# Slot pacing of the depthwise-convolution taps on the Scalar and Vector engines, with the lane runner and the padding step

A Trainium2 kernel in raw Bass, reviewed for correctness before it was run.

## The reference

~~~python
import jax, jax.numpy as jnp
from jax import lax
import numpy as np
import math
D_MODEL = 2048
BATCH = 1
SEQ = 256
DEPTH = 1
CHUNK = 64
D_CONV = 1024
CONV_WIDTH = 31
N_HEADS = 16
HEAD_DIM = 64
D_ATTN = N_HEADS * HEAD_DIM
IDX_HEADS = 16
IDX_DIM = 64
TOPK_MAX = 256
Q_BLOCK = 128
N_BRANCH = 2
D_FF = -(-8 * D_MODEL // (3 * 256)) * 256
EPS = 1e-6
SZ_GLU = 2 * D_CONV
SZ_IQ = IDX_HEADS * IDX_DIM
SZ_GATE = N_BRANCH * D_MODEL
OFF_1 = SZ_GLU
OFF_2 = OFF_1 + D_ATTN
OFF_3 = OFF_2 + D_ATTN
OFF_4 = OFF_3 + D_ATTN
OFF_5 = OFF_4 + SZ_IQ
OFF_6 = OFF_5 + IDX_DIM
OFF_7 = OFF_6 + IDX_HEADS
D_IN = OFF_7 + SZ_GATE
def rms_norm(x, g):
    xf = x.astype(jnp.float32)
    y = xf * lax.rsqrt(jnp.mean(xf * xf, axis=-1, keepdims=True) + EPS)
    return (y * g.astype(jnp.float32)).astype(x.dtype)
def layer_norm(x, g, b):
    xf = x.astype(jnp.float32)
    mu = jnp.mean(xf, axis=-1, keepdims=True)
    var = jnp.mean(jnp.square(xf - mu), axis=-1, keepdims=True)
    y = (xf - mu) * lax.rsqrt(var + EPS)
    return (y * g.astype(jnp.float32) + b.astype(jnp.float32)).astype(x.dtype)
def conv_branch(u_glu, w_dw, b_dw, g_ln, b_ln, w_out):
    a, gt = jnp.split(u_glu, 2, axis=-1)
    u = a * jax.nn.sigmoid(gt)
    u = lax.conv_general_dilated(
        u, w_dw[:, None, :], window_strides=(1,),
        padding=[(CONV_WIDTH - 1, 0)],
        dimension_numbers=("NWC", "WIO", "NWC"),
        feature_group_count=D_CONV) + b_dw
    u = jax.nn.silu(layer_norm(u, g_ln, b_ln))
    return u @ w_out
def sparse_attn_branch(q, k, v, q_idx, k_idx, w_idx, w_out):
    B, S = q.shape[0], q.shape[1]
    topk = min(TOPK_MAX, S // 4)
    nblk = S // Q_BLOCK
    qb_all = q.reshape(B, nblk, Q_BLOCK, N_HEADS, HEAD_DIM).transpose(1, 0, 2, 3, 4)
    qi_all = q_idx.reshape(B, nblk, Q_BLOCK, IDX_HEADS, IDX_DIM).transpose(1, 0, 2, 3, 4)
    wi_all = w_idx.reshape(B, nblk, Q_BLOCK, IDX_HEADS).transpose(1, 0, 2, 3)
    k4 = k.reshape(B, S, N_HEADS, HEAD_DIM)
    v4 = v.reshape(B, S, N_HEADS, HEAD_DIM)
    k_idx_f = k_idx.astype(jnp.float32)
    key_chunk = jnp.arange(S) // CHUNK
    idx_scale = (IDX_DIM ** -0.5) * (IDX_HEADS ** -0.5)
    attn_scale = HEAD_DIM ** -0.5
    gather = jax.vmap(lambda t, i: t[i])
    def block(args):
        blk, qb, qib, wb = args
        pos = blk * Q_BLOCK + jnp.arange(Q_BLOCK)
        q_chunk = pos // CHUNK
        admissible = key_chunk[None, :] <= q_chunk[:, None]
        rel = jax.nn.relu(jnp.einsum("bqhd,bsd->bqhs", qib.astype(jnp.float32), k_idx_f))
        score = jnp.einsum("bqhs,bqh->bqs", rel, wb.astype(jnp.float32)) * idx_scale
        score = jnp.where(admissible[None], score, -jnp.inf)
        _, sel = lax.top_k(score, topk)
        valid = key_chunk[sel] <= q_chunk[None, :, None]
        k_sel = gather(k4, sel)
        v_sel = gather(v4, sel)
        logits = jnp.einsum("bqhd,bqkhd->bqhk", qb, k_sel).astype(jnp.float32) * attn_scale
        logits = jnp.where(valid[:, :, None, :], logits, -jnp.inf)
        p = jax.nn.softmax(logits, axis=-1).astype(v4.dtype)
        return jnp.einsum("bqhk,bqkhd->bqhd", p, v_sel)
    out = lax.map(block, (jnp.arange(nblk), qb_all, qi_all, wi_all))
    out = out.transpose(1, 0, 2, 3, 4).reshape(B, S, D_ATTN)
    return out @ w_out
def first_inputs(seed: int = 0) -> dict:
    key = jax.random.key(seed)
    ks = jax.random.split(key, 20)
    f32 = jnp.float32
    def nrm(k, shape, fan_in, gain=1.0):
        return jax.random.normal(k, shape, f32) * (gain * fan_in ** -0.5)
    def ones_noise(k, shape):
        return 1.0 + 0.05 * jax.random.normal(k, shape, f32)
    L = DEPTH
    return {
        "x": jax.random.normal(ks[0], (BATCH, SEQ, D_MODEL), f32),
        "c": jax.random.normal(ks[1], (BATCH, D_MODEL), f32),
        "w_ada": nrm(ks[2], (L, D_MODEL, 6 * D_MODEL), D_MODEL, 0.5),
        "b_ada": 0.02 * jax.random.normal(ks[3], (L, 6 * D_MODEL), f32),
        "g_pre_mix": ones_noise(ks[4], (L, D_MODEL)),
        "w_in": nrm(ks[5], (L, D_MODEL, D_IN), D_MODEL),
        "w_dw": nrm(ks[6], (L, CONV_WIDTH, D_CONV), CONV_WIDTH),
        "b_dw": 0.02 * jax.random.normal(ks[7], (L, D_CONV), f32),
        "g_conv_ln": ones_noise(ks[8], (L, D_CONV)),
        "b_conv_ln": 0.02 * jax.random.normal(ks[9], (L, D_CONV), f32),
        "w_conv_out": nrm(ks[10], (L, D_CONV, D_MODEL), D_CONV),
        "w_attn_out": nrm(ks[11], (L, D_ATTN, D_MODEL), D_ATTN),
        "w_o": nrm(ks[12], (L, D_MODEL, D_MODEL), D_MODEL),
        "g_post_mix": ones_noise(ks[13], (L, D_MODEL)),
        "g_pre_ffn": ones_noise(ks[14], (L, D_MODEL)),
        "w_gate": nrm(ks[15], (L, D_MODEL, D_FF), D_MODEL),
        "w_up": nrm(ks[16], (L, D_MODEL, D_FF), D_MODEL),
        "w_down": nrm(ks[17], (L, D_FF, D_MODEL), D_FF),
        "g_post_ffn": ones_noise(ks[18], (L, D_MODEL)),
    }
def first_block(x, c, w_ada, b_ada, g_pre_mix, w_in, w_dw, b_dw, g_conv_ln, b_conv_ln,
              w_conv_out, w_attn_out, w_o, g_post_mix, g_pre_ffn, w_gate, w_up, w_down,
              g_post_ffn):
    c_act = jax.nn.silu(c)
    for l in range(DEPTH):
        mod = c_act @ w_ada[l] + b_ada[l]
        sh1, sc1, gt1, sh2, sc2, gt2 = jnp.split(mod[:, None, :], 6, axis=-1)
        h = rms_norm(x, g_pre_mix[l]) * (1.0 + sc1) + sh1
        proj = h @ w_in[l]
        u_glu, q, k, v, qi, ki, wi, gates = jnp.split(
            proj, [OFF_1, OFF_2, OFF_3, OFF_4, OFF_5, OFF_6, OFF_7], axis=-1)
        y_conv = conv_branch(u_glu, w_dw[l], b_dw[l], g_conv_ln[l], b_conv_ln[l], w_conv_out[l])
        y_attn = sparse_attn_branch(q, k, v, qi, ki, wi, w_attn_out[l])
        g = jax.nn.sigmoid(gates.astype(jnp.float32)).astype(x.dtype)
        g_conv, g_attn = jnp.split(g, 2, axis=-1)
        mixed = (g_conv * y_conv + g_attn * y_attn) @ w_o[l]
        x = x + gt1 * rms_norm(mixed, g_post_mix[l])
        h = rms_norm(x, g_pre_ffn[l]) * (1.0 + sc2) + sh2
        f = (jax.nn.silu(h @ w_gate[l]) * (h @ w_up[l])) @ w_down[l]
        x = x + gt2 * rms_norm(f, g_post_ffn[l])
    return x
MIX_WIDTH = D_MODEL
ATTN_WIDTH = MIX_WIDTH // 2
CONV_WIDTH_2 = MIX_WIDTH - ATTN_WIDTH
N_HEADS_2 = 8
HEAD_DIM_2 = ATTN_WIDTH // N_HEADS_2
QK_DIM = HEAD_DIM_2 // 2
CONV_K = 3
D_FF_2 = ((8 * D_MODEL + 3 * 256 - 1) // (3 * 256)) * 256
N_BUCKETS = 32
MAX_DISTANCE = 128
NORM_EPS = 1e-6
SUBLN_EPS = 1e-5
IN_COLS = 3 * ATTN_WIDTH + 3 * CONV_WIDTH_2
def rms_norm_2(x, g, eps=NORM_EPS):
    xf = x.astype(jnp.float32)
    y = xf * lax.rsqrt(jnp.mean(xf * xf, axis=-1, keepdims=True) + eps)
    return (y * g.astype(jnp.float32)).astype(x.dtype)
def rel_bucket(dist):
    n = jnp.maximum(dist, 0)
    max_exact = N_BUCKETS // 2
    nf = jnp.maximum(n, max_exact).astype(jnp.float32)
    large = max_exact + (jnp.log(nf / max_exact) / math.log(MAX_DISTANCE / max_exact)
                         * (N_BUCKETS - max_exact)).astype(jnp.int32)
    large = jnp.minimum(large, N_BUCKETS - 1)
    return jnp.where(n < max_exact, n, large)
def diff_attention(q, k, v, lam, rel_bias):
    b, s = q.shape[0], q.shape[1]
    nb = s // Q_BLOCK
    scale = QK_DIM ** -0.5
    k_pos = jnp.arange(s, dtype=jnp.int32)
    q_blocks = q.reshape(b, nb, Q_BLOCK, N_HEADS_2, 2, QK_DIM).transpose(1, 0, 2, 3, 4, 5)
    starts = jnp.arange(nb, dtype=jnp.int32) * Q_BLOCK
    def block(args):
        q_blk, start = args
        q_pos = start + jnp.arange(Q_BLOCK, dtype=jnp.int32)
        dist = q_pos[:, None] - k_pos[None, :]
        bias = jnp.transpose(rel_bias[rel_bucket(dist)], (2, 0, 1)).astype(jnp.float32)
        logits = jnp.einsum('bqhcd,bkhcd->bhcqk', q_blk, k).astype(jnp.float32) * scale
        logits = logits + bias[None, :, None]
        logits = jnp.where(dist >= 0, logits, -jnp.inf)
        p = jax.nn.softmax(logits, axis=-1)
        w = (p[:, :, 0] - lam * p[:, :, 1]).astype(v.dtype)
        return jnp.einsum('bhqk,bkhe->bqhe', w, v)
    o = lax.map(block, (q_blocks, starts))
    return o.transpose(1, 0, 2, 3, 4).reshape(b, s, N_HEADS_2, HEAD_DIM_2)
def short_conv(h, w):
    return lax.conv_general_dilated(
        h, w[:, None, :].astype(h.dtype), window_strides=(1,),
        padding=[(CONV_K - 1, 0)], dimension_numbers=('NWC', 'WIO', 'NWC'),
        feature_group_count=h.shape[-1])
def second_inputs(seed: int = 0) -> dict:
    key = jax.random.key(seed)
    ks = jax.random.split(key, 20)
    f32 = jnp.float32
    nrm = lambda k, shape, s: jax.random.normal(k, shape, f32) * s
    gain = lambda k, shape: 1.0 + 0.05 * jax.random.normal(k, shape, f32)
    return {
        "x": jax.random.normal(ks[0], (BATCH, SEQ, D_MODEL), f32),
        "w_in": nrm(ks[1], (DEPTH, D_MODEL, IN_COLS), D_MODEL ** -0.5),
        "w_out": nrm(ks[2], (DEPTH, MIX_WIDTH, D_MODEL), MIX_WIDTH ** -0.5),
        "lambda_q1": nrm(ks[3], (DEPTH, QK_DIM), 0.1),
        "lambda_k1": nrm(ks[4], (DEPTH, QK_DIM), 0.1),
        "lambda_q2": nrm(ks[5], (DEPTH, QK_DIM), 0.1),
        "lambda_k2": nrm(ks[6], (DEPTH, QK_DIM), 0.1),
        "subln_gain": gain(ks[7], (DEPTH, HEAD_DIM_2)),
        "conv_w": nrm(ks[8], (DEPTH, CONV_K, CONV_WIDTH_2), CONV_K ** -0.5),
        "conv_norm_gain": gain(ks[9], (DEPTH, CONV_WIDTH_2)),
        "rel_bias": nrm(ks[10], (N_BUCKETS, N_HEADS_2), 0.5),
        "w_gate": nrm(ks[11], (DEPTH, D_MODEL, D_FF_2), D_MODEL ** -0.5),
        "w_up": nrm(ks[12], (DEPTH, D_MODEL, D_FF_2), D_MODEL ** -0.5),
        "w_down": nrm(ks[13], (DEPTH, D_FF_2, D_MODEL), D_FF_2 ** -0.5),
        "norm_mix_pre": gain(ks[14], (DEPTH, D_MODEL)),
        "norm_mix_post": gain(ks[15], (DEPTH, D_MODEL)),
        "norm_ffn_pre": gain(ks[16], (DEPTH, D_MODEL)),
        "norm_ffn_post": gain(ks[17], (DEPTH, D_MODEL)),
    }
def second_block(x, w_in, w_out, lambda_q1, lambda_k1, lambda_q2, lambda_k2, subln_gain,
              conv_w, conv_norm_gain, rel_bias, w_gate, w_up, w_down,
              norm_mix_pre, norm_mix_post, norm_ffn_pre, norm_ffn_post):
    b, s, _ = x.shape
    A, C = ATTN_WIDTH, CONV_WIDTH_2
    split_at = [A, 2 * A, 3 * A, 3 * A + C, 3 * A + 2 * C]
    for l in range(DEPTH):
        lambda_init = 0.8 - 0.6 * math.exp(-0.3 * l)
        hn = rms_norm_2(x, norm_mix_pre[l])
        proj = hn @ w_in[l]
        q, k, v, gate_b, gate_c, hc = jnp.split(proj, split_at, axis=-1)
        q = q.reshape(b, s, N_HEADS_2, 2, QK_DIM)
        k = k.reshape(b, s, N_HEADS_2, 2, QK_DIM)
        v = v.reshape(b, s, N_HEADS_2, HEAD_DIM_2)
        lam = (jnp.exp(jnp.sum(lambda_q1[l].astype(jnp.float32) * lambda_k1[l].astype(jnp.float32)))
               - jnp.exp(jnp.sum(lambda_q2[l].astype(jnp.float32) * lambda_k2[l].astype(jnp.float32)))
               + lambda_init)
        a = diff_attention(q, k, v, lam, rel_bias)
        a = rms_norm_2(a, subln_gain[l], SUBLN_EPS) * (1.0 - lambda_init)
        a = a.reshape(b, s, A)
        c = gate_b * short_conv(gate_c * hc, conv_w[l])
        c = rms_norm_2(c, conv_norm_gain[l])
        mix = jnp.concatenate([a, c], axis=-1) @ w_out[l]
        x = x + rms_norm_2(mix, norm_mix_post[l])
        hn = rms_norm_2(x, norm_ffn_pre[l])
        f = (jax.nn.silu(hn @ w_gate[l]) * (hn @ w_up[l])) @ w_down[l]
        x = x + rms_norm_2(f, norm_ffn_post[l])
    return x
def setup_inputs(seed=0):
    out = dict(first_inputs(seed))
    for name, value in second_inputs(seed + 1).items():
        if name != "x":
            out[name + "_2"] = value
    return out
def reference(
    x, c, w_ada, b_ada, g_pre_mix, w_in, w_dw, b_dw, g_conv_ln, b_conv_ln, w_conv_out,
    w_attn_out, w_o, g_post_mix, g_pre_ffn, w_gate, w_up, w_down, g_post_ffn, w_in_2, w_out_2,
    lambda_q1_2, lambda_k1_2, lambda_q2_2, lambda_k2_2, subln_gain_2, conv_w_2,
    conv_norm_gain_2, rel_bias_2, w_gate_2, w_up_2, w_down_2, norm_mix_pre_2, norm_mix_post_2,
    norm_ffn_pre_2, norm_ffn_post_2,
):
    x = first_block(
        x, c, w_ada, b_ada, g_pre_mix, w_in, w_dw, b_dw, g_conv_ln, b_conv_ln, w_conv_out,
        w_attn_out, w_o, g_post_mix, g_pre_ffn, w_gate, w_up, w_down, g_post_ffn,
    )
    return second_block(
        x, w_in_2, w_out_2, lambda_q1_2, lambda_k1_2, lambda_q2_2, lambda_k2_2, subln_gain_2,
        conv_w_2, conv_norm_gain_2, rel_bias_2, w_gate_2, w_up_2, w_down_2, norm_mix_pre_2,
        norm_mix_post_2, norm_ffn_pre_2, norm_ffn_post_2,
    )
_drawn_inputs = setup_inputs
def setup_inputs(seed=0):
    import zlib
    import numpy as np
    out = dict(_drawn_inputs(seed))
    spreads = {}
    factors = {'b_conv_ln': 5.285,
     'g_post_ffn': 2.715,
     'lambda_q2_2': 8.0,
     'lambda_k2_2': 8.0,
     'lambda_q1_2': 8.0,
     'lambda_k1_2': 8.0,
     'subln_gain_2': 2.93}
    for name, (base, spread) in spreads.items():
        noise = np.random.default_rng([zlib.crc32(name.encode()), seed]).standard_normal(out[name].shape)
        drawn = base * np.exp(spread * noise) if base else spread * noise
        out[name] = __import__('jax').numpy.asarray(drawn.astype(out[name].dtype))
    for name, factor in factors.items():
        out[name] = (out[name] * factor).astype(out[name].dtype)
    return out
~~~

## The kernel before

This version deadlocked:

~~~text
DeadlockException: Deadlock detected!
simulate(): machine quiescent with 19 timeline(s) still parked — deadlock:
  core 0 I-1960: parked on SemWait { wait: SyncWait { sync_type: semaphore, id: 150, ant_name: Some("cv_dve"), wait_mode: sem_ge_imm, wait_value: Some(1), wait_reg: None }, receive_overhead_ns: 8 }
  core 0 I-1961: parked on DeviceAcquire { device: Engine { engine: Activation, component: WAIT_STAGE }, role: OTHER, parts: DeviceParts { mask: 65535, mode: 0 } }
  core 0 I-1962: parked on DeviceAcquire { device: Engine { engine: Activation, component: WAIT_STAGE }, role: OTHER, parts: DeviceParts { mask: 65535, mode: 0 } }
  core 0 I-1963: parked on DeviceAcquire { device: Engine { engine: Activation, component: WAIT_STAGE }, role: OTHER, parts: DeviceParts { mask: 65535, mode: 0 } }
  core 0 I-1965: parked on DeviceAcquire { device: Engine { engine: Activation, component: WAIT_STAGE }, role: OTHER, parts: DeviceParts { mask: 65535, mode: 0 } }
  core 0 I-1967: parked on DeviceAcquire { device: Engine { engine: Activation, component: WAIT_STAGE }, role: OTHER, parts: DeviceParts { mask: 65535, mode: 0 } }
  core 0 I-1968: parked on DeviceAcquire { device: Engine { engine: Activation, component: WAIT_STAGE }, role: OTHER, parts: DeviceParts { mask: 65535, mode: 0 } }
  core 0 I-1969: parked on DeviceAcquire { device: Engine { engine: Activation, component: WAIT_STAGE }, role: OTHER, parts: DeviceParts { mask: 65535, mode: 0 } }
[cut]
~~~

Parts that the change does not touch are left out, as marked.

~~~python
from collections import namedtuple
import numpy as np
import concourse.bass as bass
from concourse import mybir
T = 256
D = 2048
KW = 31
FCUT = [(0, 24), (24, 20)]
NRAW = 4
NSPL = 3
AHEAD = 2
ACTK = 24
FIRST = [10, 11, 0, 2, 1, 3, 8, 4, 5, 6]
Unit = namedtuple("Unit", "kind src off kt n tag value")
Piece = namedtuple("Piece", "unit half kt n chunk ks")
def vec_layout():
    at, out = 0, {}
    for name, n in [("g1", 16), ("g2", 16), ("g3", 16), ("g4", 16), ("bdw", 8), ("gln", 8), ("bln", 8),
                    ("cw2", 24), ("cn2", 8), ("sub", 1), ("bada", 96), ("wdw", 8 * KW), ("lam", 256)]:
        out[name] = (at, n)
        at += n
    return out, at
# ... lines 23 to 80 left out
def make_plan():
# ... lines 82 to 106 left out
    for j in range(4):
        p.cols(p.chunk("attn", j, "at", "DVE"), "w_attn_out", j, range(2), 2, 0.75)
    p.here("conv")
    for j in range(4):
        p.cols(p.chunk("conv", j, "ct", "DVE"), "w_conv_out", j, range(2), 2, 0.5)
    p.here("wo")
    for j in range(4):
# ... lines 114 to 136 left out
        for d in range(2):
            ch = p.chunk("out2c", c + d, "ct2", "DVE", st=two[d].st, first=False, apart=c + d == 3)
            p.cols(ch, "w_out_2", c + d, range(2, 4), 4)
    plan_ffn(p, 1, "_2")
    p.here("end")
    return p
def plan_ffn(p, layer, ext):
    for part, (f0, fn) in enumerate(FCUT):
        p.here(f"ffn{layer}{part}")
        for c in range(fn // 4):
            ch = p.chunk("gate", (layer, part, c), f"f{layer}", "ACT")
            p.cols(ch, "w_gate" + ext, f0 // 4 + c, range(4), 4)
            ch = p.chunk("up", (layer, part, c), f"f{layer}", "DVE")
            p.cols(ch, "w_up" + ext, f0 // 4 + c, range(4), 4, 0.25)
        p.here(f"down{layer}{part}")
        for j in range(4):
            ch = p.chunk("down", (layer, part, j), f"a{layer}{part}", "DVE" if part else "ACT")
            p.cols(ch, "w_down" + ext, j, range(f0 // 4, (f0 + fn) // 4), 11, 0.25)
class Steps:
    def __init__(self, nc, name, steps):
        self.sem = nc.alloc_semaphore(name)
        self.value = {s: i + 1 for i, s in enumerate(steps)}
        self.n = 0
    def __call__(self, *step):
        return self.sem, self.value[step if len(step) > 1 else step[0]]
    def one(self, *step):
        self.n += 1
        assert self(*step)[1] == self.n, (step, self.n)
        return self.sem, 1
class Waits:
    def __init__(self, engine):
        self.engine, self.passed = engine, {}
    def wait_ge(self, sem, value):
        if self.passed.get(sem.name, 0) < value:
            self.passed[sem.name] = value
            self.engine.wait_ge(sem, value)
class Lane:
    def __init__(self):
        self.jobs, self.n = [], 0
    def begin(self, slot, job):
        self.n += 1
        self.jobs.append([slot, self.n, job])
    def slot(self, s):
        for job in sorted(j for j in self.jobs if j[0] <= s):
            try:
                job[0] = s + (next(job[2]) or 1)
            except StopIteration:
                self.jobs.remove(job)
def build(nc, A):
    f32 = mybir.dt.float32
    f32r = mybir.dt.float32r
    ALU = mybir.AluOpType
    ACT = mybir.ActivationFunctionType
    AX = mybir.AxisListType
    NEG = -1.0e30
    OUTSIDE = -3.0e38
    TAKEN = -3.4e38
    EPS = 1e-6
    LAM0 = 0.8 - 0.6 * float(np.exp(-0.3 * 0))
    P = make_plan()
    M = P.mark
    NP = len(P.pieces)
    def sb(name, shape, dt=f32):
        return nc.alloc_sbuf_tensor(name, [128] + shape, dt)
    X = sb("X", [2, D])
    raw = [sb(f"raw{i}", [4, 512]) for i in range(NRAW)]
    whi = [sb(f"whi{i}", [1024], f32r) for i in range(NSPL)]
    wlo = [sb(f"wlo{i}", [1024], f32r) for i in range(NSPL)]
    HTh = sb("HTh", [16, T], f32r)
    HTl = sb("HTl", [16, T], f32r)
    GT = sb("GT", [D])
    ident = sb("ident", [128])
    ones = sb("ones", [128])
    vl, nv = vec_layout()
    VECS = sb("VECS", [nv])
    GTC = sb("GTC", [2, 16])
    PR0 = sb("PR0", [4, T])
    MA = sb("MA", [2, 16])
    MB = sb("MB", [2, 16])
    STT = sb("STT", [256])
    LC = sb("LC", [8])
    LS = sb("LS", [16])
    SUMS = sb("SUMS", [60])
    WI = sb("WI", [2, 16])
    P0 = (nc.sbuf_base + 63) // 64 * 64
    def at(name, off, shape, dt=f32):
        return nc.alloc_sbuf_tensor_at(name, [128] + shape, dt, offset=P0 + off)
    qT = at("qT", 0, [8, T])
    kT = at("kT", 8192, [8, T])
    CTh = at("CTh", 0, [8, T], f32r)
    CTl = at("CTl", 8192, [8, T], f32r)
    qiT = at("qiT", 16384, [8, T])
    SS = [at(f"SS{i}", 16384 + 4096 * i, [4, 256]) for i in range(2)]
    VV = at("VV", 24576, [2, 1024])
    GC = at("GC", 16384, [2, D])
    xT = at("xT", 16384, [16, T])
    uT = at("uT", 32768, [8, KW - 1 + T])
    sq = at("sq", 32768, [8, T])
    cv = at("cv", 41984, [8, T])
# ... lines 236 to 238 left out
    SC = at("SC", 67584, [2, T])
    MK = at("MK", 69632, [2, T])
    RB = at("RB", 41984, [8, 128])
    RD = at("RD", 50176, [8, 384])
    O2 = at("O2", 66560, [2, 1024])
    OH = at("OH", 71680, [384])
    PR = [PR0, at("PR1", 71680, [4, T])]
    LAMJ = at("LAMJ", 71680 + 1536, [128])
    PART = [at(f"PART{i}", o, [2, 512]) for i, o in enumerate([32768, 0, 4096, 8192, 12288, 46080])]
# ... lines 248 to 250 left out
    FO = at("FO", 50176, [2, D])
    FO2 = at("FO2", 16384, [2, D])
    GPB = at("GPB", 66560, [D])
    u2T = at("u2T", 32768, [8, 2 + T])
    BT = at("BT", 41984, [8, 256])
    CB = GT
    cv2 = GT[:, :].rearrange("p (c t) -> p c t", c=8)
    MIX = X
    RR = SUMS[:, 56:60]
    assert P0 + 75776 + 2048 * 6 <= nc.sbuf_usable_end
    bank = [nc.alloc_psum_tensor(f"bank{i}", [128, 512], f32) for i in range(8)]
# ... lines 262 to 284 left out
    S = nc.alloc_semaphore
# ... lines 286 to 294 left out
    R = range
# ... lines 296 to 309 left out
    TJ = [(n, t) for n in ("qi0", "qi4", "u0", "u4", "q0", "q4", "k0") for t in R(2)] + ["ki", ("k4", 0), ("k4", 1)]
    tj_pe = steps("tj_pe", TJ)
    tj_act = steps("tj_act", TJ[:14] + ["ki", "wi"] + TJ[15:])
    two_dve = steps("two_dve", [0, 1])
# ... lines 314 to 322 left out
    TAPS = [(j, hf) for j in R(KW) for hf in R(2)]
    ON_ACT = [j % 4 != 3 for j in R(KW)]
    cv_mul = steps("cv_mul", [(j, hf, i) for j, hf in TAPS if ON_ACT[j] for i in R(4)])
    cv_dve = steps("cv_dve", ["pad", *[(j, hf, i) for j, hf in TAPS if j for i in R(1 if ON_ACT[j] else 4)],
                              "mu", "centre", "mean", "inv", "norm", *[("lo", c) for c in R(8)]])
    cv_pe = steps("cv_pe", ["sum", "sqsum"])
# ... lines 329 to 337 left out
    QT = [(q, t) for q in R(4) for t in R(2)]
    TQ = [(q, t) for t in R(2) for q in R(4)]
# ... lines 340 to 368 left out
    dif_dve = [steps(f"dif{t}_dve", [(k, g) for g in R(4) for k in
                                     ("l0", "l1", "l2", "l3", "max", "rec", "lm0", "a0", "w0", "lm1", "a1", "w1")]
                     + ["mean", "inv", "norm", "ev0", "lo0", "ev1", "lo1"]) for t in R(2)]
    c2_dve = steps("c2_dve", ["pad", *[(j, c) for c0 in (0, 4) for j in R(3) for c in R(c0, c0 + 4)], "mean", "inv",
                              *[("norm", c) for c in R(8)], *[("lo", c) for c in R(0, 8, 2)]])
    c2_act = steps("c2_act", ["sq", "root", *[("hi", c) for c in R(0, 8, 2)]])
# ... lines 375 to 378 left out
    def chunk_of(kind, j):
        return next(ch for ch in P.chunks if ch.kind == kind and ch.j == j and ch.last)
    def empty(kind, j, t):
        ch = chunk_of(kind, j)
# ... lines 383 to 395 left out
    XS = {"h": (HTh, HTl), "g0": (HTh, HTl), "f0": (HTh, HTl), "f1": (HTh, HTl), "mix": (HTh, HTl), "at": (ATh, ATl),
# ... lines 397 to 416 left out
            w.wait_ge(*dif_act[1](f"hi{k // 4}"))
        elif x == "ct2":
            w.wait_ge(*c2_act("hi", k // 2 * 2))
        else:
            w.wait_ge(*f_act[int(x[1])](int(x[2]), k // 4, 1))
    def wait_lo(w, x, k):
        if x == "h":
            w.wait_ge(*fh_dve("lo", k))
        elif x == "at":
            w.wait_ge(*att_dve[0]("lo", k // 2))
            w.wait_ge(*att_dve[1]("lo", k // 2))
        elif x == "ct":
            w.wait_ge(*cv_dve("lo", k))
        elif x == "mix":
            w.wait_ge(*mt_dve(k // 4, 1))
        elif x == "f0":
            w.wait_ge(*m_dve("lo", k // 2 * 2))
        elif x == "g0":
            w.wait_ge(*g_dve[1](k))
        elif x == "f1":
            w.wait_ge(*g_dve[2](k))
        elif x == "at2":
            w.wait_ge(*dif_dve[0](f"lo{k // 4}"))
            w.wait_ge(*dif_dve[1](f"lo{k // 4}"))
        elif x == "ct2":
            w.wait_ge(*c2_dve("lo", k // 2 * 2))
        else:
            w.wait_ge(*f_dve[int(x[1])](int(x[2]), k // 4, 1))
    TJ_SRC = {"qi0": (stg[4], stg[5]), "k4": (stg[4], stg[5]), "qi4": (PART[0][:, 0, :], PART[0][:, 1, :]),
              "u0": (PART[1][:, 0, :], PART[1][:, 1, :]), "u4": (PART[3][:, 0, :], PART[3][:, 1, :]),
              "q0": (X[:, 0, cs(0)], X[:, 1, cs(0)]), "q4": (X[:, 0, cs(1)], X[:, 1, cs(1)]),
              "k0": (X[:, 0, cs(2)], X[:, 1, cs(2)])}
    def tj_ready(name, t):
        if name == "qi0":
            return empty("first0", 3, t)
        if name == "k4":
            return empty("k1", 0, t)
        if name in ("u0", "u4"):
            return u_dve(int(name == "u4"), t)
        return empty("part", (3, {"qi4": 1, "q0": 7, "q4": 8, "k0": 9}[name]), t)
    TJ_SLOT = [63, 64, 65, 66, 71, 72, 75, 76, 77, 78, 79, 80, 81, 82, 83, 91, 92]
    SEL0 = M["kiwi"] + 4
    ATT0 = M["kiwi"] + 16
    CONV0 = 78
    SUM0 = 163
    GT_SLOT = [M["conv"] + 6, M["down01"] - 2]
    B0, B1, B2, B3 = M["ffn00"], M["in2"], M["ffn10"], M["end"]
    DIF0 = M["conv2"] - 10
    def part_banks(q):
        return bank[4 + 2 * (q % 2)], bank[5 + 2 * (q % 2)]
    def part_before(n, q):
        return 4 * (q - 2) + 3
    def dif_bank(t, k):
        return {"L0": (7, 6), "L1": (5, 5), "TR": (7, 5), "PV": (7, 6), "OT0": (7, 5), "OT1": (7, 6)}[k][t]
    def rows_of(n, j, t):
        if n == 0:
            return empty("wo", j, t)
        if n == 2:
            return empty("out2c", j, t)
        return times[n](j, t)
    def sync(e):
        w = Waits(e)
        def load(i):
            u = P.units[i]
            if i >= NRAW:
                old = P.units[i - NRAW]
                if old.kind == "mm":
                    p = first_piece[i - NRAW]
                    w.wait_ge(hi_done, p + 2)
                    w.wait_ge(lo_done, p + 2)
                else:
                    w.wait_ge(ada_done, old.value)
            n = u.kt * u.n
            src = A[u.src]
            e.dma_start(flat(i)[:, 0:n], bass.AP(src.tensor, src.offset + u.off, [[n, 128], [1, n]])).then_inc(
                raw_in[i % NRAW], 16)
        for i in R(len(P.units)):
            load(i)
        n = 0
        for t in R(2):
            for q in R(4):
                w.wait_ge(*res_dve[3](q, t))
                e.dma_start(A["out"][tk(t), cs(q)], X[:, t, cs(q)]).then_inc(out_done, 16)
                n += 16
        w.wait_ge(out_done, n)
    first_piece = {}
    for p in R(NP - 1, -1, -1):
        first_piece[P.pieces[p].unit] = p
    def arrived(w, i):
        w.wait_ge(raw_in[i % NRAW], 16 * (i // NRAW + 1))
    def tensor(e):
# ... lines 508 to 586 left out
        def t_job(n):
# ... lines 588 to 590 left out
            if TJ[n] == "ki":
# ... lines 592 to 594 left out
                for t in R(2):
                    i = e.transpose(bank[5][:, T + 80 * t:T + 80 * t + 80], stg[4][0:80, tk(t)], ident[0:80, 0:80])
                i.then_inc(*tj_pe.one("ki"))
            else:
                name, t = TJ[n]
                w.wait_ge(*tj_ready(name, t))
                transposes(bank[5], TJ_SRC[name][t], 4).then_inc(*tj_pe.one(name, t))
            yield 1
        def select(t):
            nk = 128 * (t + 1)
            b = bank[6 + (t == 0)]
            w.wait_ge(*tj_act("qi4", 1))
            w.wait_ge(*tj_act("ki"))
            w.wait_ge(*empty("part", (3, 9), 1))
# ... lines 609 to 658 left out
        def conv_sums():
            w.wait_ge(*cv_dve(KW - 1, 1, 0))
            w.wait_ge(*att_dve[0]("lo", 3))
            for c in R(8):
# ... lines 663 to 670 left out
        def mix_t(j, t):
# ... lines 672 to 675 left out
            else:
                w.wait_ge(*cv_dve("inv"))
                w.wait_ge(*att_dve[1]("lo", 3))
            transposes(b, MIX[:, t, cs(j)], 4).then_inc(*mt_pe.one(j, t))
# ... lines 680 to 728 left out
        def act_t(n, part, c, t):
            b = bank[6 + t]
            ch = next(x for x in P.chunks if x.kind == "up" and x.j == (n, part, c))
            w.wait_ge(emptied["DVE"], ch.emptied[t])
            before = f_items[n].index((part, c, t)) - 2
# ... lines 734 to 830 left out
        for j in R(4):
            for t in R(2):
                lane.begin(M["conv"] + 4 * j + 5 + t, mix_t(j, t))
        for n, b in enumerate((B0, B1, B2)):
            lane.begin(b, norm_parts(n))
# ... lines 836 to 847 left out
    def scalar(e):
# ... lines 849 to 860 left out
        def evict(ch):
            for t in R(2):
                B = bank[2 * ch.st + t]
# ... lines 864 to 872 left out
                elif ch.kind == "kiwi" and t == 0:
                    w.wait_ge(*summed(ch, t))
                    w.wait_ge(*tj_pe("qi0", 1))
                    copy(stg[4][0:80, 0:T], bank[2 * ch.st][0:80, 0:T]).then_inc(emptied["ACT"], 1)
                elif ch.kind == "k1":
                    w.wait_ge(*summed(ch, t))
                    w.wait_ge(*tj_pe("ki"))
                    copy(stg[4 + t][:, :], B[:, :]).then_inc(emptied["ACT"], 1)
                elif ch.kind == "v1":
                    w.wait_ge(*summed(ch, t))
                    copy(VV[:, t, cs(1)], B[:, :]).then_inc(emptied["ACT"], 1)
                elif ch.kind in ("ga", "gc"):
                    w.wait_ge(*summed(ch, t))
                    if ch.kind == "ga":
                        w.wait_ge(*tj_pe("k0", 1))
                        dst = MIX
                    else:
# ... lines 890 to 893 left out
                elif ch.kind in ("wo", "out2c"):
# ... lines 895 to 905 left out
                    elif i < 6:
                        w.wait_ge(*gt_pe(0, 3))
                        w.wait_ge(*cv_dve("norm"))
                        for u in R(2):
                            w.wait_ge(*att_pe[u]("OT", 3))
# ... lines 911 to 991 left out
        def t_job(n):
            w.wait_ge(*(tj_pe("ki") if TJ[n] == "ki" else tj_pe(*TJ[n])))
            if TJ[n] == "ki":
                copy(kiT[:, :], bank[5][:, 0:T]).then_inc(*tj_act.one("ki"))
                copy(WI[:, :, :], tri(bank[5][:, T:T + 160], 2)[:, :, 64:80]).then_inc(*tj_act.one("wi"))
            else:
                name, t = TJ[n]
                dst, c0, skip = {"qi": (qiT, 0, 0), "u0": (uT, 0, KW - 1), "u4": (uT, 4, KW - 1), "q0": (qT, 0, 0),
                                 "q4": (qT, 4, 0), "k0": (kT, 0, 0), "k4": (kT, 4, 0)}.get(name, (qiT, int(name[-1]), 0))
                if name == "qi0":
# ... lines 1002 to 1015 left out
                yield 1
        def attend(t):
            nk = 128 * (t + 1)
            bs = [bank[7]] if t == 0 else [bank[6], bank[5]]
            for g in R(4):
                par = g % 2
                yield 2
                w.wait_ge(*att_dve[t]("max", g))
                for r in R(4):
                    e.activation(SS[t][:, r, 0:nk], SS[t][:, r, 0:nk], ACT.Exp, bias=att_mx[t][par][:, r:r + 1],
                                 accum_out=att_sm[t][par][:, r:r + 1]).then_inc(*att_act[t].one(f"e{r}", g))
                yield 1
                w.wait_ge(*att_pe[t]("TR", g))
                if g == 0:
                    w.wait_ge(*sel_dve[t]("s", 7, 1))
                    w.wait_ge(*sel_dve[1 - t]("s", 7, 1))
                for p in R(t + 1):
                    if g:
                        w.wait_ge(*att_pe[t]("PV", g - 1))
                    copy(stg[[0, 1, 3][t + p]][:, :], bs[p][:, :]).then_inc(*att_act[t].one(f"cp{p}", g))
                yield 3
                w.wait_ge(*att_pe[t]("OT", g))
                w.wait_ge(scr_in, 16)
                copy(ATh[:, 2 * g:2 * g + 2, tk(t)], tri(bs[0][:, 0:256], 2)).then_inc(*att_act[t].one("hi", g))
                yield 2
        def conv_products():
            w.wait_ge(*tj_act("u4", 1))
            w.wait_ge(*cv_dve("pad"))
            w.wait_ge(*rb_pe(7))
            w.wait_ge(*pro_dve("lam1"))
            for n, (j, hf) in enumerate(TAPS):
                if ON_ACT[j]:
                    if j:
                        before = j - 1 if ON_ACT[j - 1] else j - 2
                        if before > 0:
                            w.wait_ge(*cv_dve(before, hf, 0))
                    for i in R(4):
                        c = 4 * hf + i
                        src = uT[:, c, j:j + T]
                        k = vec("wdw", c * KW + j)
                        if j:
                            m = copy(PR[hf][:, i, :], src, k)
                        else:
                            m = e.activation(cv[:, c, :], src, ACT.Identity, bias=vec("bdw", c), scale=k)
                        m.then_inc(*cv_mul.one(j, hf, i))
                if n % 4 != 1:
                    yield 1
        def conv_act():
            w.wait_ge(*cv_dve("centre"))
            e.activation(sq[:, :, :].rearrange("p a b -> p (a b)"), cv[:, :, :].rearrange("p a b -> p (a b)"),
                         ACT.Square).then_inc(*cv_act.one("sq"))
            yield 2
            w.wait_ge(*cv_dve("mean"))
            e.activation(stg[5][:, 0:T], stg[5][:, 0:T], ACT.Sqrt).then_inc(*cv_act.one("root"))
            yield 1
            w.wait_ge(*cv_dve("norm"))
            for t in R(2):
                w.wait_ge(*att_pe[t]("L", 3))
            for c in R(8):
                e.activation(cv[:, c, :], cv[:, c, :], ACT.Silu, bias=vec("bln", c), scale=vec("gln", c)).then_inc(
                    *cv_act.one("silu", c))
                w.wait_ge(*cv_act("silu", c))
                copy(CTh[:, c, :], cv[:, c, :]).then_inc(*cv_act.one("hi", c))
                if c % 2:
                    yield 1
        def row_load(name, *after):
            for a in after:
                w.wait_ge(*a)
            e.dma_start(GPB[:, :], A[name].partition_broadcast(128)).then_inc(row_in, 16)
            yield 1
        def mix_t(j, t):
            w.wait_ge(*mt_pe(j, t))
            copy(HTh[:, 4 * j:4 * j + 4, tk(t)], tri(bank[6 + t][:, :], 4), 0.5).then_inc(*mt_act.one(j, t))
            yield 1
        def gt_diagonals(n):
            w.wait_ge(*ada_of((2, 5)[n], 15))
            w.wait_ge(*pro_pool("ident"))
            for j in R(4):
                if j >= 2:
                    w.wait_ge(*gt_pe(n, j - 2))
                elif n:
                    w.wait_ge(*f_pe[0](1, 3, 1))
                else:
                    w.wait_ge(*att_pe[0]("PV", 3))
                    w.wait_ge(*att_pe[1]("PV", 3))
                for i in R(4):
                    copy(stg[j % 2][:, i * 128:i * 128 + 128], ident[:, :], GTC[:, n, 4 * j + i:4 * j + i + 1]).then_inc(
                        *gt_act.one(n, j, i))
                yield 2
        def x_again():
            w.wait_ge(*mt_pe(3, 1))
            for t in R(2):
# ... lines 1108 to 1268 left out
        for t in R(2):
            lane.begin(SEL0, select(t))
            lane.begin(ATT0 + 5 * (t == 0), attend(t))
        lane.begin(CONV0, conv_products())
        lane.begin(SUM0 + 1, conv_act())
        lane.begin(ATT0 + 38, row_load("g_post_mix", *[att_dve[t]("l3", 3) for t in R(2)], rb_pe(7), pro_dve("lam3")))
        for j in R(4):
            for t in R(2):
                lane.begin(M["conv"] + 4 * j + 5 + t, mix_t(j, t))
        lane.begin(M["wo"] + 4, x_again())
        lane.begin(GT_SLOT[0], gt_diagonals(0))
# ... lines 1280 to 1303 left out
    def vector(e):
        w = Waits(e)
        lane = Lane()
        M_, A_, S_ = ALU.mult, ALU.add, ALU.subtract
# ... lines 1308 to 1344 left out
        def times_row(n, j, t, src):
# ... lines 1346 to 1349 left out
            if n in (0, 2):
                dst = (FO if n == 0 else FO2)[:, t, cs(j)]
                if n == 0:
                    w.wait_ge(pe_done, M["conv"])
                else:
                    for u in R(2):
# ... lines 1356 to 1364 left out
        def evict(ch):
            for t in R(2):
                B = bank[2 * ch.st + t][:, :]
# ... lines 1368 to 1373 left out
                elif ch.kind == "attn":
                    w.wait_ge(*summed(ch, t))
                    w.wait_ge(*empty("ga", ch.j, t))
                    stt(MIX[:, t, cs(ch.j)], MIX[:, t, cs(ch.j)], 1.0, B, A_, M_).then_inc(emptied["DVE"], 1)
                elif ch.kind == "conv":
                    w.wait_ge(*summed(ch, t))
                    w.wait_ge(*empty("gc", ch.j, t))
# ... lines 1381 to 1419 left out
        def two_idents():
            w.wait_ge(*tj_pe("qi0", 1))
            for r in R(2):
                e.tensor_copy(stg[4][0:64, T + 64 * r:T + 64 * r + 64], ident[0:64, 0:64]).then_inc(*two_dve.one(r))
# ... lines 1424 to 1440 left out
                    m.then_inc(*sd.one("s", hp, r))
                    prev = ("s", hp, r)
                yield 1
            w.wait_ge(*sd(*prev))
            e.memset(SC[0:64, t, nk - 64:nk], OUTSIDE).then_inc(*sd.one("outside"))
            prev = ("outside",)
            for r in R(8):
                w.wait_ge(*sd(*prev))
                e.max(m8[t][r % 2], sc).then_inc(*sd.one("max", r))
                w.wait_ge(*sd("max", r))
                e.match_replace(sc, m8[t][r % 2], sc, TAKEN).then_inc(*sd.one("out", r))
                prev = ("out", r)
                if r % 2:
                    yield 1
            w.wait_ge(*sd(*prev))
            e.tensor_scalar(MK[:, t, 0:nk], sc, TAKEN, NEG, ALU.not_equal, M_).then_inc(*sd.one("mask"))
        def attend(t):
            nk = 128 * (t + 1)
            bs = [bank[7]] if t == 0 else [bank[6], bank[5]]
            ad = att_dve[t]
            w.wait_ge(*sel_dve[0]("mask"))
            w.wait_ge(*sel_dve[1]("mask"))
            for g in R(4):
                par = g % 2
                w.wait_ge(*att_pe[t]("L", g))
                for r in R(4):
                    src = (bs[0], bank[5])[r % 2][:, r // 2 * 256:r // 2 * 256 + nk]
                    stt(SS[t][:, r, 0:nk], src, 0.125, MK[:, t, 0:nk], M_, A_).then_inc(*ad.one(f"l{r}", g))
                w.wait_ge(*ad("l3", g))
                e.tensor_reduce(att_mx[t][par], SS[t][:, :, 0:nk], AX.X, ALU.max, negate=True).then_inc(*ad.one("max", g))
                yield 3
                w.wait_ge(*att_act[t]("e3", g))
                e.reciprocal(att_rc[t][par], att_sm[t][par]).then_inc(*ad.one("rec", g))
                yield 2
                w.wait_ge(*att_pe[t]("PV", g))
                w.wait_ge(*ad("rec", g))
                if g:
                    w.wait_ge(*att_pe[t]("OT", g - 1))
                e.tensor_tensor(tri(stg[2 + 2 * t][:, 0:256], 4), tri(bs[0][:, 0:256], 4),
                                att_rc[t][par].unsqueeze(2).to_broadcast([128, 4, 64]), M_).then_inc(*ad.one("norm", g))
                yield 1
                w.wait_ge(*att_act[t]("hi", g))
                e.tensor_tensor(ATl[:, 2 * g:2 * g + 2, tk(t)], tri(bs[0][:, 0:256], 2),
                                r32(ATh[:, 2 * g:2 * g + 2, tk(t)]), S_).then_inc(*ad.one("lo", g))
                yield 2
        def conv_before(j, hf):
            if j > 1:
                w.wait_ge(*cv_dve(j - 1, hf, 0 if ON_ACT[j - 1] else 3))
            else:
                w.wait_ge(*cv_mul(0, hf, 3))
        def conv():
            w.wait_ge(*tj_pe("qi4", 1))
            e.memset(uT[:, :, 0:KW - 1], 0.0).then_inc(*cv_dve.one("pad"))
            w.wait_ge(*tj_act("u4", 1))
            w.wait_ge(*cv_dve("pad"))
            for n, (j, hf) in enumerate(TAPS[2:]):
                h4 = slice(4 * hf, 4 * hf + 4)
                if ON_ACT[j]:
                    w.wait_ge(*cv_mul(j, hf, 3))
                    conv_before(j, hf)
                    e.tensor_tensor(cv[:, h4, :], cv[:, h4, :], PR[hf][:, :, :], A_).then_inc(*cv_dve.one(j, hf, 0))
                else:
                    conv_before(j, hf)
                    for i in R(4):
                        c = 4 * hf + i
                        stt(cv[:, c, :], uT[:, c, j:j + T], vec("wdw", c * KW + j), cv[:, c, :], M_, A_).then_inc(
                            *cv_dve.one(j, hf, i))
                if n % 3 != 1:
                    yield 1 + (n % 3 == 2)
            yield 1
            mean = stg[5][:, 0:T].unsqueeze(1).to_broadcast([128, 8, T])
            w.wait_ge(*cv_pe("sum"))
            w.wait_ge(*tj_pe("k4", 1))
            e.tensor_scalar(stg[5][:, 0:T], bank[7][:, 0:T], 1.0 / 1024, None, M_).then_inc(*cv_dve.one("mu"))
            w.wait_ge(*cv_dve("mu"))
            e.tensor_tensor(cv[:, :, :], cv[:, :, :], mean, S_).then_inc(*cv_dve.one("centre"))
            yield 3
            w.wait_ge(*cv_pe("sqsum"))
            w.wait_ge(*cv_dve("centre"))
            e.tensor_scalar(stg[5][:, 0:T], bank[7][:, 0:T], 1.0 / 1024, EPS, M_, A_).then_inc(*cv_dve.one("mean"))
            yield 1
            w.wait_ge(*cv_act("root"))
            e.reciprocal(stg[5][:, 0:T], stg[5][:, 0:T]).then_inc(*cv_dve.one("inv"))
            w.wait_ge(*cv_dve("inv"))
            e.tensor_tensor(cv[:, :, :], cv[:, :, :], mean, M_).then_inc(*cv_dve.one("norm"))
            yield 1
            for c in R(8):
                w.wait_ge(*cv_act("hi", c))
                e.tensor_tensor(CTl[:, c, :], cv[:, c, :], r32(CTh[:, c, :]), S_).then_inc(*cv_dve.one("lo", c))
                if c % 2:
                    yield 1
        def mix_t(j, t):
            hs = slice(4 * j, 4 * j + 4)
            w.wait_ge(*mt_act(j, t))
            stt(HTl[:, hs, tk(t)], tri(bank[6 + t][:, :], 4), 0.5, r32(HTh[:, hs, tk(t)]), M_, S_).then_inc(
                *mt_dve.one(j, t))
            yield 1
        def scale_row(n):
            w.wait_ge(row_in, 16 * (n + 1))
            for j in R(4):
                w.wait_ge(*gt_pe(n, j))
                e.tensor_tensor(GPB[:, cs(j)], bank[4][:, :], GPB[:, cs(j)], M_).then_inc(*row_dve.one(n, j))
                yield 2
        def add(n, q, t):
            src = (FO, FO, FO2, FO)[n]
            w.wait_ge(*res_dve[n](f"inv{t}"))
            w.wait_ge(*rows_of(n, q, t))
            if n == 0:
                w.wait_ge(x_in[t], 32)
            else:
                w.wait_ge(*res_dve[n - 1](q, t))
            stt(X[:, t, cs(q)], src[:, t, cs(q)], rr_res[n][:, t:t + 1], X[:, t, cs(q)], M_, A_).then_inc(
                *res_dve[n].one(q, t))
        def mean(n, out, k, t, after, name):
# ... lines 1555 to 1684 left out
        def pad2():
            w.wait_ge(pe_done, B1)
            e.memset(u2T[:, :, 0:2], 0.0).then_inc(*c2_dve.one("pad"))
            yield 1
        def taps(c0):
            for t in R(2):
                w.wait_ge(*t2_act("u", c0 // 4, t))
            w.wait_ge(*c2_dve("pad"))
            w.wait_ge(*ada_of(5, 15))
            for j in R(3):
# ... lines 1695 to 1721 left out
                w.wait_ge(*c2_act("hi", c))
                e.tensor_tensor(pair(CTl, c), cv2[:, c:c + 2, :].rearrange("p a b -> p (a b)"), r32(pair(CTh, c)),
                                S_).then_inc(*c2_dve.one("lo", c))
            yield 1
        e.memset(ones[:, :], 1.0).then_inc(*pro_dve.one("ones"))
        w.wait_ge(vec_in, 16)
        lamv = vec("lam", 0, 256).rearrange("p (a b c) -> p a b c", a=2, b=2)
        lj = tri(LAMJ[:, :], 2)
        e.tensor_tensor(lj, lamv[:, :, 0, :], lamv[:, :, 1, :], M_).then_inc(*pro_dve.one("lam0"))
        w.wait_ge(*pro_dve("lam0"))
        e.tensor_reduce(LC[:, 0:2], lj, AX.X, A_).then_inc(*pro_dve.one("lam1"))
        for i in R(3):
            ada(i)
        w.wait_ge(*pro_act("sq", 1, 3))
        e.tensor_reduce(rr1, tri(ss1, 2), AX.X, A_).then_inc(*pro_dve.one("ssum"))
        w.wait_ge(*pro_dve("ssum"))
        e.tensor_scalar(rr1, rr1, 1.0 / D, EPS, M_, A_).then_inc(*pro_dve.one("mean"))
        ada(3)
        w.wait_ge(*pro_act("root"))
        e.reciprocal(rr1, rr1).then_inc(*pro_dve.one("inv"))
        w.wait_ge(*pro_dve("inv"))
        w.wait_ge(*pro_pool("ident"))
        for t in R(2):
            e.tensor_scalar(stg[4][:, tk(t)], ident[:, :], rr1[:, t:t + 1], None, M_).then_inc(*pro_dve.one(f"dg{t}"))
        w.wait_ge(*pro_act("exp"))
        e.tensor_tensor(LC[:, 5:6], LC[:, 3:4], LC[:, 2:3], S_).then_inc(*pro_dve.one("lam2"))
        w.wait_ge(*pro_dve("lam2"))
        e.tensor_scalar(LC[:, 6:7], LC[:, 5:6], -LAM0, None, A_).then_inc(*pro_dve.one("lam3"))
        e.tensor_scalar(LC[:, 4:5], vec("sub"), 1.0 - LAM0, None, M_).then_inc(*pro_dve.one("sub08"))
        for i in R(4, 8):
            ada(i)
        mod(1, 0)
        for _ in first_h(0):
            pass
        for j, s in enumerate((17, 37, 57)):
            lane.begin(s, first_h(j + 1))
        for j in R(4):
            lane.begin(M["wo"] + 28, mod_job(4, j))
        for j in R(2):
            for t in R(2):
                lane.begin(69 + 4 * j, u_mul(j, t))
        lane.begin(80, two_idents())
        for t in R(2):
            lane.begin(SEL0, select(t))
            lane.begin(ATT0 + 5 * (t == 0), attend(t))
        lane.begin(CONV0 + 1, conv())
        for j in R(4):
            for t in R(2):
                lane.begin(M["conv"] + 4 * j + 5 + t, mix_t(j, t))
        lane.begin(GT_SLOT[0] + 1, scale_row(0))
        lane.begin(GT_SLOT[1] + 1, scale_row(1))
        lane.begin(B0, norm_modulated())
        lane.begin(B1, norm_gained(1))
        lane.begin(B2, norm_gained(2))
        for n in R(2):
            for part, c, t in f_items[n]:
                lane.begin(M[f"ffn{n}{part}"] + 16 * c + 18 + t, act_t(n, part, c, t))
        lane.begin(B1 + 10, pad2())
        for t in R(2):
            lane.begin(DIF0 + 6 * (t == 0), differ(t))
        for j in R(2):
            lane.begin(M["conv2"] + 24 * j + 19, taps(4 * j))
            for t in R(2):
                lane.begin(T2_SLOT["g"] + 24 * j + 1 + t, gate_t(j, t))
        lane.begin(M["out2"] + 5, conv2())
        for s in R(-AHEAD, NP + 1):
            if s + AHEAD < NP:
                if s >= 0:
                    for i in P.ada_at.get(s + AHEAD, ()):
                        ada(i)
                low(s + AHEAD)
            if s - 1 in ends:
                evict(ends[s - 1])
            if s >= 0:
                lane.slot(s)
            if s == NP:
                residual(3)
                for q, t in TQ[1:]:
                    if (q, t) == (3, 1):
                        late(3, 1)
                    add(3, q, t)
    def gpsimd(e):
        w = Waits(e)
        e.memset(ident[:, :], 0.0).then_inc(*pro_pool.one("zero"))
        w.wait_ge(*pro_pool("zero"))
        e.affine_select(out=ident[:, :], in_=ident[:, :], compare_op=ALU.not_equal, fill=1.0, base=0,
                        pattern=[[-1, 128]], channel_multiplier=1).then_inc(*pro_pool.one("ident"))
        e.dma_start(RB[0:33, :, :], A["relb"]).then_inc(rb_in, 16)
        e.dma_start(OH[0:33, :], A["onehot"]).then_inc(rb_in, 16)
        w.wait_ge(*rb_act(7))
        e.dma_start(A["scratch"], RD[:, :, :]).then_inc(scr_in, 16)
# ... lines 1813 to 1822 left out
def tiles(w):
    K, N = w.shape
# ... lines 1825 to 1827 left out
def arrays_of(inp):
    g = {k: np.asarray(v) for k, v in inp.items()}
    w_in = g["w_in"][0]
    vec = {
# ... lines 1832 to 1836 left out
        "bada": rows(g["b_ada"][0]),
        "wdw": g["w_dw"][0].reshape(KW, 8, 128).transpose(2, 1, 0).reshape(128, 8 * KW),
        "lam": np.broadcast_to(np.concatenate([g["lambda_q1_2"][0], g["lambda_k1_2"][0],
                                               g["lambda_q2_2"][0], g["lambda_k2_2"][0]])[None], (128, 256)),
# ... lines 1841 to 1862 left out
def program(nc, arrays):
    A = {}
    for name, a in arrays.items():
        A[name] = nc.dram_tensor("in_" + name, a.shape, mybir.dt.from_np(a.dtype), kind="ExternalInput").ap()
    A["scratch"] = nc.dram_tensor("scratch", (128, 8, 384), mybir.dt.float32, kind="Internal").ap()
    A["out"] = nc.dram_tensor("out", (T, D), mybir.dt.float32, kind="ExternalOutput").ap()
# ... lines 1869 to 1878 left out
~~~

## The change

The convolution splits each half-tap between two engines. ScalarE forms the products in `PR[hf]`, VectorE adds them into `cv`, and every fourth tap is done wholly on VectorE. The change gives both engines one timetable, `conv_slot(n) = CONV0 + 4 * n // 3`, with VectorE one slot behind, so that the last tap ends just before the channel sums at `SUM0`. Zeroing the left padding of `uT` becomes its own job, eight slots before the first product, so ScalarE no longer waits for a later VectorE slot. The lane runner now takes the yielded distance literally.

~~~diff
--- before.py
+++ after.py
@@ -178,9 +178,10 @@
         self.jobs.append([slot, self.n, job])
     def slot(self, s):
         for job in sorted(j for j in self.jobs if j[0] <= s):
             try:
-                job[0] = s + (next(job[2]) or 1)
+                while job[0] <= s:
+                    job[0] = s + next(job[2])
             except StopIteration:
                 self.jobs.remove(job)
 def build(nc, A):
     f32 = mybir.dt.float32
@@ -458,8 +459,10 @@
     SEL0 = M["kiwi"] + 4
     ATT0 = M["kiwi"] + 16
     CONV0 = 78
     SUM0 = 163
+    def conv_slot(n):
+        return CONV0 + 4 * n // 3
     GT_SLOT = [M["conv"] + 6, M["down01"] - 2]
     B0, B1, B2, B3 = M["ffn00"], M["in2"], M["ffn10"], M["end"]
     DIF0 = M["conv2"] - 10
     def part_banks(q):
@@ -1057,10 +1060,9 @@
                             m = copy(PR[hf][:, i, :], src, k)
                         else:
                             m = e.activation(cv[:, c, :], src, ACT.Identity, bias=vec("bdw", c), scale=k)
                         m.then_inc(*cv_mul.one(j, hf, i))
-                if n % 4 != 1:
-                    yield 1
+                yield conv_slot(n + 1) - conv_slot(n)
         def conv_act():
             w.wait_ge(*cv_dve("centre"))
             e.activation(sq[:, :, :].rearrange("p a b -> p (a b)"), cv[:, :, :].rearrange("p a b -> p (a b)"),
                          ACT.Square).then_inc(*cv_act.one("sq"))
@@ -1482,16 +1484,18 @@
                 w.wait_ge(*att_act[t]("hi", g))
                 e.tensor_tensor(ATl[:, 2 * g:2 * g + 2, tk(t)], tri(bs[0][:, 0:256], 2),
                                 r32(ATh[:, 2 * g:2 * g + 2, tk(t)]), S_).then_inc(*ad.one("lo", g))
                 yield 2
+        def conv_pad():
+            w.wait_ge(*tj_pe("qi4", 1))
+            e.memset(uT[:, :, 0:KW - 1], 0.0).then_inc(*cv_dve.one("pad"))
+            yield 1
         def conv_before(j, hf):
             if j > 1:
                 w.wait_ge(*cv_dve(j - 1, hf, 0 if ON_ACT[j - 1] else 3))
             else:
                 w.wait_ge(*cv_mul(0, hf, 3))
         def conv():
-            w.wait_ge(*tj_pe("qi4", 1))
-            e.memset(uT[:, :, 0:KW - 1], 0.0).then_inc(*cv_dve.one("pad"))
             w.wait_ge(*tj_act("u4", 1))
             w.wait_ge(*cv_dve("pad"))
             for n, (j, hf) in enumerate(TAPS[2:]):
                 h4 = slice(4 * hf, 4 * hf + 4)
@@ -1504,10 +1508,9 @@
                     for i in R(4):
                         c = 4 * hf + i
                         stt(cv[:, c, :], uT[:, c, j:j + T], vec("wdw", c * KW + j), cv[:, c, :], M_, A_).then_inc(
                             *cv_dve.one(j, hf, i))
-                if n % 3 != 1:
-                    yield 1 + (n % 3 == 2)
+                yield conv_slot(n + 3) - conv_slot(n + 2)
             yield 1
             mean = stg[5][:, 0:T].unsqueeze(1).to_broadcast([128, 8, T])
             w.wait_ge(*cv_pe("sum"))
             w.wait_ge(*tj_pe("k4", 1))
@@ -1763,9 +1766,10 @@
         lane.begin(80, two_idents())
         for t in R(2):
             lane.begin(SEL0, select(t))
             lane.begin(ATT0 + 5 * (t == 0), attend(t))
-        lane.begin(CONV0 + 1, conv())
+        lane.begin(CONV0 - 8, conv_pad())
+        lane.begin(conv_slot(2) + 1, conv())
         for j in R(4):
             for t in R(2):
                 lane.begin(M["conv"] + 4 * j + 5 + t, mix_t(j, t))
         lane.begin(GT_SLOT[0] + 1, scale_row(0))
~~~

## The check

The check is the build for the chip, then a run in the instruction-level simulator with its race detector on. The run must end, and the outputs must be finite and agree with the reference within bounds. The ways it can end:

A. it passes
B. a data race: two accesses to the same memory (SBUF, PSUM or DRAM) that nothing orders, a PSUM bank conflict among them
C. a semaphore race: a wait that different increments can meet, or an increment or clear that is not ordered with a wait and can change what the wait sees
D. deadlock or hang: instructions wait on each other for ever, whether the build finds the cycle, the simulator stops, or the run times out
E. NaN or inf turns up in an output or on the way
F. wrong values: finite, but they differ from the reference by more than the check allows
G. a read of memory that was never written or still holds another tile's data, or an access out of bounds
H. the build refuses the kernel: no space, an operand or instruction that the hardware rules do not allow, or a check of the builder such as low-precision accumulation
I. the chip stops the program with an error

## The review, before the run

**Old deadlock.** ScalarE waited for `pad` in slot 78, and VectorE issued it in slot 79, behind `low(81)`. That `low` presumably needs the high half ScalarE makes in slot 79. `conv_pad` now runs in slot 70 and waits only for `tj_pe("qi4", 1)` (PE slot 66). That cycle is gone.

**Tap timetable.** `conv_slot` gives 78, 79, 80, 82, 83, 84, 86, and so on, so no step is zero.
- ScalarE runs half-tap n in `conv_slot(n)`; VectorE runs it in `conv_slot(n)+1`, starting at 81.
- ScalarE's reuse wait on `cv_dve(before, hf, 0)` names half-tap n-2 or n-4, at the latest in VectorE slot `conv_slot(n)-1`.
- VectorE waits for ScalarE's previous slot. Neither wait points forward.
- The last add is in slot 160. VectorE waits for `cv_pe("sum")` in 162, and PE presumably starts `conv_sums` at 163. `low(164)` is already issued by then, so this is reachable.

**Counts.** `cv_dve` still starts with `pad`, then the taps in `TAPS` order. `cv_mul` is unchanged. The `one` assertions hold.

**Lane runner.** A bare `yield` would now raise, but every visible one has a positive value.

**uT padding.** It overlaps `PART[0]` (32768..36864), whose readers end at `tj_pe("qi4", 1)`. Safe.

**cv against PART[5].** `cv[4..7]` is 46080..50176, the same bytes as `PART[5]`. The early pad no longer orders the last reader of `PART[5]`, probably the slot-74 evict. ScalarE's split of piece 80 should need PE past piece 77, hence VectorE's `low(77)` from slot 75. That chain appears to close it.

**PR[1], the doubtful place.** It lies at 71680 with shape `[4, T]`, so it covers 71680..75776. `conv_products` guards the earlier owners, `OH` (`rb_pe(7)`) and `LAMJ` (`pro_dve("lam1")`).

The next owner is `GPB = at("GPB", 66560, [D])`. It covers 66560..74752, so three of the four 1024-byte blocks of `PR[1]` lie inside it.

ScalarE fills it by DMA: `lane.begin(ATT0 + 38, row_load("g_post_mix", ...))`. The plan puts 10 columns × 4 quarters × 2 pieces before `kiwi`. That gives `M["kiwi"] = 80`, `ATT0 = 96`, and the load in slot 134. `TJ_SLOT` (`ki` at 83, `k4` at 91) agrees.

Its waits are `att_dve[t]("l3", 3)` (VectorE slots 120 and 125), `rb_pe(7)` and `pro_dve("lam3")`. None names the convolution, which now runs until slot 160:
- Slot 134: ScalarE does half-tap 42, (21, 0), then issues the load.
- Slot 135: half-tap 43, (21, 1), writes `PR[1]`. Its wait is `cv_dve(20, 1, 0)`; nothing waits on `row_in`.
- VectorE reads `PR[1]` for (20, 1) in slot 133 and for (21, 1) in slot 136. The load is ordered against neither: half-tap 42 waited only for `cv_dve(20, 0, 0)`.

Program order on ScalarE does not help. The Trainium skill's page "DMA: Bandwidth & Descriptors" gives the completion semaphore as the ordering a kernel has for landed data, and only VectorE's `scale_row` waits on it, around slot 185. The DMA write and the product writes and reads therefore share bytes with nothing between them. Without a detector, later products would still overwrite columns 1280 to 2047 of the gain row and give wrong values.

**Deadlock elsewhere.** Slots 79 to 133 interleave the taps with `select` and `attend`. The visible `attend` waits look at the same or earlier slots. The hidden part of `select` is the residue.

**Numerics.** Bias enters once, at tap 0. `PR0` and `cv` are written before they are read.

**Least trust:** the `row_load("g_post_mix", ...)` at `ATT0 + 38` against `PR[1]`.

A 5%, B 75%, C 2%, D 11%, E 1%, F 3%, G 1%, H 2%, I 0%

Forecast: B.

## The result

The version failed with a data race.

~~~text
RaceCondition: Single-core race (core 0)
WRITE(GPB_89) without proper synchronization with prior op READ(PR1_71) which is DVE instruction #542, but this WRITE is only synchronized with DVE instructions through #540. The current op is SDMA packets on HWDGE queue of Activation (qActDynamicHW) engines 0,1,2,3,4,5,6,7,8,9,10,11,12,13,14,15 (#4 on engine 0).
Prior Instruction I-6032 : DVE TensorTensor wait:S[cv_dve]>=69 out=[dt.float32@cv_61_set+1024:[[2048, 128], [1, 1024]]] in=[dt.float32@cv_61_set+1024:[[2048, 128], [1, 1024]], dt.float32@PR1_71_set:[[1024, 128], [1, 1024]]] op=AluOpType.add  update:S[cv_dve]++1
Current Instruction I-2413 : ACT DMACopy wait:S[pro_dve]>=10 out=[dt.float32@GPB_89_set:[[2048, 128], [1, 2048]]] in=[dt.float32@in_g_post_mix_set:[[0, 128], [1, 2048]]] queue=qActDynamicHW mode=Copy oob_is_err=True cce_op=AluOpType.bypass single_packet=False ant_dge_precooked=True  update:S[row_in]+=16
~~~

## The repair

A later version passed the same check. Against the failing version:

~~~diff
--- before.py
+++ after.py
@@ -1267,19 +1267,19 @@
             lane.begin(TJ_SLOT[n], t_job(n))
         for j in R(2):
             for t in R(2):
                 lane.begin(69 + 4 * j, u_tanh(j, t))
         for t in R(2):
             lane.begin(SEL0, select(t))
             lane.begin(ATT0 + 5 * (t == 0), attend(t))
         lane.begin(CONV0, conv_products())
         lane.begin(SUM0 + 1, conv_act())
-        lane.begin(ATT0 + 38, row_load("g_post_mix", *[att_dve[t]("l3", 3) for t in R(2)], rb_pe(7), pro_dve("lam3")))
+        lane.begin(SUM0 + 2, row_load("g_post_mix", *[att_dve[t]("l3", 3) for t in R(2)], cv_dve(KW - 1, 1, 0)))
         for j in R(4):
             for t in R(2):
                 lane.begin(M["conv"] + 4 * j + 5 + t, mix_t(j, t))
         lane.begin(M["wo"] + 4, x_again())
         lane.begin(GT_SLOT[0], gt_diagonals(0))
         lane.begin(GT_SLOT[1], gt_diagonals(1))
         lane.begin(B0, norm_modulated())
         lane.begin(B1, norm_gained(1))
         lane.begin(B2, norm_gained(2))
~~~

## Why

**The fault.** The line is `lane.begin(ATT0 + 38, row_load("g_post_mix", ...))` in `scalar`. Its DMA fills `GPB = at("GPB", 66560, [D])`, bytes 66560 to 74752. `PR[1]` is `at("PR1", 71680, [4, T])`, bytes 71680 to 75776. They share 3072 bytes, three of the four 1024-byte blocks of `PR[1]`. The load waits for `att_dve[t]("l3", 3)`, `rb_pe(7)` and `pro_dve("lam3")`. None of these says that the convolution is done with `PR[1]`.

**Which read the tool names.** In `cv_dve`, `pad` is 1 and the steps up to tap 3 end at 13. Each further group of four taps adds 14, so tap 19 ends at 69, which is `(19, 1, 3)`. The add that waits for it in `conv_before` is half-tap (20, 1). The printed output at `cv_61_set+1024` is `cv[4..7]`, so `hf` is 1, which agrees. The load's printed wait, `S[pro_dve]>=10`, matches `lam3` by the visible order of `pro_dve` steps.

**Order.** Half-tap (20, 1) has index 41. VectorE runs it in slot `conv_slot(41) + 1` = 133. With `M["kiwi"]` = 80, derived in the review, the load stands in ScalarE's slot 134, after the products of (21, 0), whose wait is `cv_dve(20, 0, 0)`. ScalarE's wait for `cv_dve(20, 1, 0)` comes only with the products of (21, 1), in slot 135. When the load issues, ScalarE therefore has no knowledge of add (20, 1). The message says the same: the write is ordered through DVE #540, and the read is #542. That #540 is add (20, 0) is consistent but not printed.

**What the change did.** By the old yields, ScalarE's last product stood in slot 124, before the load. The new timetable ends it in `conv_slot(61)` = 159, so the load now falls in the middle of the taps. VectorE's old schedule reached slot 137, so even then no printed wait ordered the last add before the load. The old version deadlocked, so this was not run.

**The repair.** It is one line. The load moves to `SUM0 + 2`, slot 165, and waits for `cv_dve(KW - 1, 1, 0)`, the last add (step 103). VectorE makes that add only after `cv_mul(30, 1, 3)`, the last product. The wait therefore covers every write that the convolution makes to `PR[1]` and every read it makes of it.

The slot had to move too. At slot 134 that wait would stop ScalarE ahead of the products which the awaited add needs, a deadlock by reading (not run).

Job `conv_act`, in slot 164, already waits for `cv_dve("centre")`, step 105. If ScalarE's hidden `w` is the usual `Waits`, the new explicit wait emits nothing, and the move alone would order the load (not run). The explicit wait still states the dependency.

Dropping `rb_pe(7)` and `pro_dve("lam3")` does not weaken the order. `conv_products` waits for `rb_pe(7)` and `pro_dve("lam1")` earlier in the same stream, and `lam1` is the reduce that last reads `LAMJ`. Those removals did not cure the race.

This is a cure, not a silencing: the load now follows the convolution's last use of the shared bytes, and `scale_row` still waits on `row_in`. The repaired version passed the same check.

**Not settled.** `M["kiwi"]`, and with it the exact slot of the load, rests on left-out lines. About its place the message shows that the load was ordered behind DVE #540 and came before ScalarE learned of add (20, 1), #542.

## On a chip

It would do harm on a chip: the load can replace products before VectorE adds them, and products from (21, 1) on can overwrite columns 1280 to 2047 of the gain row before `scale_row` uses it, giving wrong values without an error. This rests on the address arithmetic and waits in the code, and on the Trainium skill's page "DMA: Bandwidth & Descriptors", which gives semaphore waits as the ordering an author has for DMA data; no chip run is shown.

## The review in hindsight

The review chose B and named the pair that the tool reported, down to the half-tap: "VectorE reads `PR[1]` for (20, 1) in slot 133", with the load in slot 134. The printed `cv_dve` wait of 69 confirms that half-tap.

Two steps decided it. The first was to ask for the next owner of the bytes of `PR[1]` and not only for the earlier ones, `OH` and `LAMJ`, which `conv_products` guards. That led from 71680..75776 to `GPB` at 66560..74752. The second was to place the unchanged `row_load` in the new timetable and to see that its waits name attention, `rb_pe` and `lam3` but no convolution step.

It also saw why ScalarE's own order gave no protection: the products before the load had waited for no tap step of `cv_dve` later than `(20, 0, 0)`. The message's gap between #540 and #542 fits that. No real flaw shows in this line of argument.

## What to carry to other kernels

When a change stretches or moves a job in time, list every buffer the job uses and look up who takes the same bytes next, including lines the change does not touch. A slot number orders nothing between engines: check that the next owner is ordered behind the last read and the last write of the bytes by every engine or DMA that uses them. For a DMA that reuses memory, check that this order holds before it is issued. When the wait is added, check that its position in the queue is not ahead of work which the awaited step needs.
